# A change to a kernel

A Trainium2 kernel in Tile for eight cores. Each change is traced through the code before it is run; then its result is given, and at the end why.

## The inputs

From the reference program:

~~~python
D_MODEL = 1024
BATCH = 1
SEQ = 1024
DEPTH = 2
N_META = 16
BLOCK = 128
MLA_HEADS = 4
Q_LORA = 256
KV_LORA = 256
QK_NOPE = 128
QK_ROPE = 64
QK_HEAD = QK_NOPE + QK_ROPE
V_HEAD = 128
MLA_WIDTH = MLA_HEADS * V_HEAD
RET_HEADS = 4
RET_HEAD = 128
RET_WIDTH = RET_HEADS * RET_HEAD
MIX_WIDTH = MLA_WIDTH + RET_WIDTH
IN_SIZES = (Q_LORA, KV_LORA, QK_ROPE, RET_WIDTH, RET_WIDTH, RET_WIDTH, RET_WIDTH)
N_IN = sum(IN_SIZES)
D_FF = -(-(8 * D_MODEL) // (3 * 256)) * 256
ROPE_BASE = 10000.0
EPS = 1e-6
NEG_INF = -1e30
kernel_name = "hybrid_mla_retention_swiglu"
_drawn_inputs = setup_float32
def setup_float32(seed: int = 0) -> dict:
    key = jax.random.key(0)
    ks = jax.random.split(key, 20)
    def w(k, shape, fan_in):
        return jax.random.normal(k, shape, jnp.float32) * fan_in ** -0.5
    def gain(k, shape):
        return 1.0 + 0.02 * jax.random.normal(k, shape, jnp.float32)
    return {
        "x": jax.random.normal(ks[0], (BATCH, SEQ, D_MODEL), jnp.float32),
        "meta_tokens": jax.random.normal(ks[1], (N_META, D_MODEL), jnp.float32),
        "attn_norm_g": gain(ks[2], (DEPTH, D_MODEL)),
        "w_in": w(ks[3], (DEPTH, D_MODEL, N_IN), D_MODEL),
        "q_a_norm_g": gain(ks[4], (DEPTH, Q_LORA)),
        "w_q_b": w(ks[5], (DEPTH, Q_LORA, MLA_HEADS * QK_HEAD), Q_LORA),
        "kv_a_norm_g": gain(ks[6], (DEPTH, KV_LORA)),
        "w_kv_b": w(ks[7], (DEPTH, KV_LORA, MLA_HEADS * (QK_NOPE + V_HEAD)), KV_LORA),
        "q_norm_g": gain(ks[8], (DEPTH, QK_HEAD)),
        "k_norm_g": gain(ks[9], (DEPTH, QK_HEAD)),
        "mla_out_norm_g": gain(ks[10], (DEPTH, MLA_WIDTH)),
        "ret_norm_g": gain(ks[11], (DEPTH, RET_WIDTH)),
        "ret_norm_b": 0.02 * jax.random.normal(ks[12], (DEPTH, RET_WIDTH), jnp.float32),
        "w_out": w(ks[13], (DEPTH, MIX_WIDTH, D_MODEL), MIX_WIDTH),
        "ffn_norm_g": gain(ks[14], (DEPTH, D_MODEL)),
        "w_gate_up": w(ks[15], (DEPTH, D_MODEL, 2 * D_FF), D_MODEL),
        "w_down": w(ks[16], (DEPTH, D_FF, D_MODEL), D_FF),
    }
def setup_float32(seed=0):
    import zlib
    import numpy as np
    out = dict(_drawn_inputs(seed))
    spreads = {}
    factors = {'q_a_norm_g': 4.605,
     'q_norm_g': 4.995,
     'k_norm_g': 4.458,
     'mla_out_norm_g': 3.331,
     'ret_norm_g': 6.061,
     'ret_norm_b': 5.621,
     'ffn_norm_g': 3.393}
    for name, (base, spread) in spreads.items():
        noise = np.random.default_rng([zlib.crc32(name.encode()), seed]).standard_normal(out[name].shape)
        drawn = base * np.exp(spread * noise) if base else spread * noise
        out[name] = __import__('jax').numpy.asarray(drawn.astype(out[name].dtype))
    for name, factor in factors.items():
        out[name] = (out[name] * factor).astype(out[name].dtype)
    return out
def setup_inputs():
    return {k: jnp.asarray(v).astype(jnp.bfloat16) for k, v in setup_float32(0).items()}
~~~

## The kernel

This version passes the check below. Parts that the changes do not touch are left out, as marked.

~~~python
import ml_dtypes
import numpy as np
import concourse.bass as bass
import concourse.tile as tile
from concourse import mybir
F32 = mybir.dt.float32
BF = mybir.dt.bfloat16
FH = mybir.dt.float16
ACT = mybir.ActivationFunctionType
ALU = mybir.AluOpType
AX = mybir.AxisListType
ALL = ("core_a", "core_b", "hbm")
GROUPS = [list(range(8))]
T = 130
EPS = 1e-6
NEG = -1e30
def input_shard_spec():
    return {"x": (None, ALL, None), "meta_tokens": (ALL, None)}
def host_tables():
    gam = 1.0 - 2.0 ** (-5.0 - np.arange(4, dtype=np.float64))
    lg = np.log(gam)
    idx = np.arange(128, dtype=np.float64)
# ... lines 23 to 25 left out
    mask = np.zeros((8, 128, 1024), np.float32)
# ... lines 27 to 29 left out
    def ang(dim, pos):
        inv = (10000.0 ** (-np.arange(0, dim, 2, dtype=np.float32) / np.float32(dim))).astype(np.float32)
        return (pos.astype(np.float32)[:, None] * inv[None, :]).astype(np.float32)
    for c in range(8):
# ... lines 34 to 36 left out
        rope[c, :, 0] = np.tile(np.cos(am).T, (4, 1))
        rope[c, :, 1] = np.tile(np.sin(am).T, (4, 1))
        rope[c, :, 2] = np.tile(np.cos(ar).T, (2, 1))
        rope[c, :, 3] = np.tile(np.sin(ar).T, (2, 1))
        q = 128 * c + np.arange(128)
        mask[c] = np.where(q[:, None] >= np.arange(1024)[None], 0.0, NEG)
# ... lines 43 to 59 left out
    zeta = np.stack([np.exp((127 - idx) * lg[h]) * ks for h in range(4)], 1)
    zm = np.zeros((128, 4))
    zm[:16] = np.stack([np.exp((15 - np.arange(16)) * lg[h]) * ks for h in range(4)], 1)
    reph = np.zeros((128, 4, 128))
# ... lines 64 to 67 left out
    def rot(D, n):
        m = np.zeros((128, 128))
        for b in range(n):
            for i in range(D // 2):
                m[b * D + i, b * D + i + D // 2] = -1.0
                m[b * D + i + D // 2, b * D + i] = 1.0
        return m
# ... lines 75 to 88 left out
def kernel(tc, ins, outs):
    nc = tc.nc
    V, S, G, P, SY = nc.vector, nc.scalar, nc.gpsimd, nc.tensor, nc.sync
# ... lines 92 to 95 left out
    with ExitStack() as st:
        cp = st.enter_context(tc.sbuf_pool(name="cst", bufs=1))
        wp = st.enter_context(tc.sbuf_pool(name="wts", bufs=1))
        ap_ = st.enter_context(tc.sbuf_pool(name="act", bufs=1))
        pp = st.enter_context(tc.psum_pool(name="ps", bufs=1))
        def mm(shape=(128, 512), dt=F32, n=None):
            return pp.tile(list(shape), dt, name="mm", tag="mm", bufs=6)
        def big(shape, dt=F32):
            return pp.tile(list(shape), dt, name="big", tag="big", bufs=1)
        SH = {"kh16": ("x16", 2), "rv16": ("x16", 2), "qh16": ("x16", 2), "rk_": ("rn", 1), "rqn": ("rn", 1), "sqn": ("sqn", 1),
              "sqn2": ("sqn", 1), "xt": ("b2k", 2), "mt": ("b2k", 2), "sq": ("b2k", 2), "om": ("b2k", 2), "hT": ("hg", 1), "identf": ("on", 2),
              "sS0": ("aa", 1), "sS1": ("hg", 1)}
        def act(name, shape, dt, bufs=1):
            tag, bufs = SH.get(name, (name, bufs))
            return ap_.tile(list(shape), dt, name=name, tag=tag, bufs=bufs)
        def bc(ap, shape):
            return ap.to_broadcast(list(shape))
        st.enter_context(tc.manual_schedule(engines={mybir.EngineType.PE, mybir.EngineType.Activation, mybir.EngineType.DVE, mybir.EngineType.SP}))
        ones = cp.tile([128, 768], BF, name="ones")
        S.dma_start(out=ones[:], in_=tabs["ones"][:, :])
        xt = act("xt", [128, 1024], BF)
        SY.dma_start(out=xt[:], in_=ins["x"][0])
        dum = cp.tile([128, 512], BF, name="dum")
        V.memset(dum[:], 0.0)
        epsc = cp.tile([128, 2], F32, name="epsc")
        V.memset(epsc[:, 0:1], EPS)
        V.memset(epsc[:, 1:2], 192 * EPS)
        def warm(n):
            pw = mm([128, 512])
            for i in range(n):
                P.matmul(pw[:], dum[:, 0:128], dum[:], start=True, stop=True)
        ga1 = cp.tile([16, 128], BF, name="ga1")
        SY.dma_start(out=ga1[:], in_=ins["attn_norm_g"].rearrange("l (k p) -> (l k) p", p=128))
        mt = act("mt", [2, 1024], BF)
        S.dma_start(out=mt[:], in_=ins["meta_tokens"][:, :])
        S.preload_act_table_set("natural_log_exp_and_others")
        rope = cp.tile([128, 4, T], F32, name="rope")
        G.dma_start(out=rope[:].rearrange("p a t -> p (a t)"), in_=tabs["rope"][bass.ds(pid * 128, 128), :])
        ga2 = cp.tile([12, 256], BF, name="ga2")
        V.memset(ga2[:], 0.0)
        gb = cp.tile([40, 128], BF, name="gb")
        off = {"k_norm_g": 8, "q_norm_g": 10}
        S.dma_start(out=ga2[0:4, 0:128], in_=ins["kv_a_norm_g"].rearrange("l (k p) -> (l k) p", p=128))
        SY.dma_start(out=ga2[8:10, 0:192], in_=ins["k_norm_g"][:, :])
        mats = cp.tile([128, 640], FH, name="mats")
        S.dma_start(out=mats[:], in_=tabs["mats"][:, :])
        pc = cp.tile([128, 164], F32, name="pc")
        G.dma_start(out=pc[:], in_=tabs["percore"][bass.ds(pid * 128, 128), :])
        mask = cp.tile([128, 1024], BF, name="mask")
        G.dma_start(out=mask[:], in_=tabs["mask"][bass.ds(pid * 128, 128), :])
        S.dma_start(out=ga2[4:8, 0:128], in_=ins["q_a_norm_g"].rearrange("l (k p) -> (l k) p", p=128))
        S.dma_start(out=ga2[10:12, 0:192], in_=ins["q_norm_g"][:, :])
        cst = cp.tile([128, 1544], FH, name="cst")
# ... lines 149 to 153 left out
        ident = mats[:, 0:128]
# ... lines 155 to 160 left out
        reph = cst[:, 1032:1544]
        mmask, mdec = pc[:, 36:100], pc[:, 100:164]
        qrz = cp.tile([128, 4, T], FH, name="qrz")
        V.memset(qrz[:], 0.0)
        pmz2 = cp.tile([128, 2, 128], FH, name="pmz2")
        V.memset(pmz2[:], 0.0)
        qmz = cp.tile([128, 3, 4, 32], FH, name="qmz")
        V.memset(qmz[:], 0.0)
        sz = cp.tile([128, 2, 128], FH, name="sz")
        V.memset(sz[:], 0.0)
        mallv = cp.tile([128, 512], FH, name="mallv")
        G.memset(mallv[:], 0.0)
        mall = cp.tile([128, 2, 512], FH, name="mall")
        G.memset(mall[:], 0.0)
        zeta = cp.tile([128, 8], F32, name="zeta")
        diag = cp.tile([128, 36, 128], FH, name="diag")
        def gains(nm, g_, n, w_=1):
            gf = cp.tile([128, w_, n], F32, name=nm + "f")
            pg = mm([128, w_, n], BF)
            for i in range(w_):
                P.transpose(pg[:, i], g_[:, 128 * i:128 * i + 128], identb[0:n, 0:n])
            V.tensor_copy(out=gf[:], in_=pg[:])
            return gf[:].rearrange("p w n -> p (w n)")
        def diags(a, b):
            for i in range(a, b):
                V.tensor_scalar(diag[:, i, :], ident, pc[:, i:i + 1], None, op0=ALU.mult)
        h = cp.tile([128, 8, T], F32, name="h")
# ... lines 188 to 194 left out
        V.tensor_copy(out=h[:, 0:4, 0:128], in_=pst[0][:])
        S.copy(h[:, 4:8, 0:128], pst[1][:])
        V.tensor_copy(out=h[:, :, 128:130], in_=psm[:])
        GN = gains("ga1", ga1, 16)
        def ring(name, shape, tag="ring", bufs=7):
            return wp.tile(list(shape), BF, name=name, tag=tag, bufs=bufs)
        queue = []
        def wdma(out, in_):
            d = SY.dma_start(out=out, in_=in_)
            queue.append(d)
            if len(queue) > 3:
                tc.add_manual_dep(d.ins, queue[-4].ins.name, mybir.DependencyInfo(mybir.DependencyClass.Sync, mybir.DependencyReason.DATA),
                                  reason="bounded queue")
        def wload(l):
            w = {}
            win = ins["w_in"][l].rearrange("(k p) n -> p k n", p=128)
            wa = wp.tile([128, 8, 576], BF, name="wa", tag="wa", bufs=1)
            wdma(wa[:, :, 256:576], win[:, :, 256:576])
            wkv = wp.tile([128, 2, 1024], BF, name="wkv", tag="wkv", bufs=1)
            wdma(wkv[:], ins["w_kv_b"][l].rearrange("(k p) n -> p k n", p=128))
            wdma(wa[:, :, 0:256], win[:, :, 0:256])
            wq = wp.tile([128, 2, 768], BF, name="wq", tag="wq", bufs=1)
# ... lines 217 to 234 left out
        def fload(l, w):
            tags = {"g5": ("kt", 1), "g6": ("vu", 2), "g7": ("vu", 2), "d4": ("kt", 1)}
            wg = ins["w_gate_up"][l].rearrange("(k p) n -> p k n", p=128)
            for i in range(11):
                t = ring("wg%d" % i, [128, 8, 512], *tags.get("g%d" % i, ("ring", 7)))
                wdma(t[:, :, 0:256], wg[:, :, 256 * i:256 * i + 256])
                wdma(t[:, :, 256:512], wg[:, :, 2816 + 256 * i:2816 + 256 * i + 256])
                w["g%d" % i] = t
            wd = ins["w_down"][l].rearrange("(k p) n -> p k n", p=128)
            for i in range(6):
                n = 4 if i < 5 else 2
                t = ring("wd%d" % i, [128, 4, 1024], *tags.get("d%d" % i, ("ring", 7)))
                for k in range(0, n, 2):
                    wdma(t[:, k:k + 2, :], wd[:, 4 * i + k:4 * i + k + 2, :])
                w["d%d" % i] = t
        def powm(o, i, eps):
            S.activation(o, i, ACT.Ln, bias=epsc[:, 0:1] if eps == EPS else epsc[:, 1:2])
            S.activation(o, o, ACT.Exp, scale=-0.5)
        GRP = ((0, 3), (3, 3), (6, 2))
        class Norm:
            def __init__(self, gain, TT):
                self.gain, self.TT = gain, TT
                self.hg = act("hg", [128, 8, T], F32)
                self.sq = act("sq", [128, 8, T], BF)
                self.ps = None
            def feed(self, a, n):
                S.activation(self.sq[:, a:a + n, 0:self.TT], h[:, a:a + n, 0:self.TT], ACT.Square)
            def sums(self, a, n):
                if self.ps is None:
                    self.ps = mm([128, T])
                for k in range(a, a + n):
                    P.matmul(self.ps[:, 0:self.TT], o1024, self.sq[:, k, 0:self.TT], start=k == 0, stop=k == 7)
            def scale(self, a, n, eng):
                eng.tensor_tensor(self.hg[:, a:a + n, 0:self.TT], h[:, a:a + n, 0:self.TT],
                                bc(self.gain[:, a:a + n].unsqueeze(2), [128, n, self.TT]), op=ALU.mult)
            def finish(self):
                TT = self.TT
                warm(4)
                hn = act("hn", [128, 8, T], FH)
                rs = act("rs", [128, T], F32)
                powm(rs[:, 0:TT], self.ps[:, 0:TT], EPS)
                for a in range(0, 6, 2):
                    V.tensor_tensor(hn[:, a:a + 2, 0:TT], self.hg[:, a:a + 2, 0:TT],
                                    bc(rs[:, 0:TT].unsqueeze(1), [128, 2, TT]), op=ALU.mult)
                for k in (6, 7):
                    V.scalar_tensor_tensor(hn[:, k, 0:TT], h[:, k, 0:TT], self.gain[:, k:k + 1], rs[:, 0:TT], op0=ALU.mult, op1=ALU.mult)
                return hn
        def lin(ps, w, c0, n, src, t0, t1):
            for k in range(8):
                P.matmul(ps, w[:, k, c0:c0 + n], src[:, k, t0:t1], start=k == 0, stop=k == 7)
# ... lines 285 to 292 left out
        S.dma_start(out=cst[:], in_=tabs["cst"][:, :])
        for l in range(2):
            first = l == 0
            TQ = T if first else 128
            hn = na.finish()
            KT = wp.tile([128, 2, 8, 3, T], FH, name="KT", tag="kt", bufs=1)
            VA = wp.tile([128, 8, 512], FH, name="VA", tag="vu", bufs=2)
            UA = wp.tile([128, 8, 512], FH, name="UA", tag="vu", bufs=2)
            if first:
                dg = iter(range(0, 36, 4))
            def diag_step():
                if first:
                    i = next(dg, None)
                    if i is not None:
                        diags(i, i + 4)
            ko, qo = off["k_norm_g"], off["q_norm_g"]
            go, bo = off["ret_norm_g"] + 4 * l, off["ret_norm_b"] + 4 * l
            def two(t, j, TT):
                if isinstance(t, list):
                    return t[j][:, :, 0:TT]
                return t[:, j, 0:2 * T].rearrange("p (a t) -> p a t", a=2)[:, :, 0:TT]
            def linear(w_, nm_, TT, js, pb):
                for j in js:
                    for i in range(2):
                        lin(two(pb, j, TT)[:, i], w_[nm_], 256 * j + 128 * i, 128, hn, 0, TT)
# ... lines 318 to 323 left out
            rq_ = act("rq_", [128, T], F32)
            ksend = act("ksend", [128, 2, 3, T], FH)
            vsend = act("vsend", [128, 512], FH)
            msend = act("msend", [2, 2, 512], FH)
            mvsend = act("mvsend", [2, 512], FH)
            rk_ = act("rk_", [128, 4, T], F32)
            sqn = act("sqn", [128, 4, T], BF)
# ... lines 331 to 346 left out
            if first:
                V.tensor_copy(out=ga2[:, 192:256], in_=ga2[:, 128:192])
                GA = gains("ga2", ga2, 12, 2)
# ... lines 350 to 377 left out
            for k in range(2):
                V.scalar_tensor_tensor(cqn[:, k, 0:TQ], pcq[:, k, 0:TQ], GA[:, 4 + 2 * l + k:5 + 2 * l + k], rq_[:, 0:TQ],
                                       op0=ALU.mult, op1=ALU.mult)
            diag_step()
            pk = big([128, 2, 512])
            for j in range(2):
                for i in range(2):
                    hh = 2 * j + i
# ... lines 386 to 408 left out
            with tc.collective(replica_groups=GROUPS, shared_outs=[KT[:], VA[:], mallv[:]], sems=4, stream="kv") as cc:
# ... lines 410 to 416 left out
                for j in range(2):
                    cc.wait_inc(cc.sems[j], inc[j], acquire=[KT[:, j]])
                cc.wait_inc(cc.sems[3], i3, acquire=[mallv[:]])
                cc.wait_inc(cc.sems[2], inc[2], acquire=[VA[:]])
            pqr = mm([128, 2, T])
            for j in range(2):
                for k in range(2):
                    P.matmul(pqr[:, j, 0:TQ], w["q"][:, k, 512 + 128 * j:640 + 128 * j], cqn[:, k, 0:TQ], start=k == 0, stop=k == 1)
            S.activation(sqr[:, :, 0:TQ], pqr[:, :, 0:TQ], ACT.Square)
            pq = big([128, 2, 512])
            for j in range(2):
                for i in range(2):
                    hh = 2 * j + i
# ... lines 430 to 436 left out
            for j in range(2):
                S.copy(kh16[:, 2 * j:2 * j + 2, :], two(prk, j, T))
            def rot(src, j, TT):
                pr = mm([128, 2, T])
                for i in range(2):
                    P.matmul(pr[:, i, 0:TT], r128T, src[:, 2 * j + i, 0:TT], start=True, stop=True)
                return pr
            def rope_out(o, ps, pr, j, TT, eng):
                t1 = act("t1", [128, 2, T], F32, bufs=2)
                t2 = act("t2", [128, 2, T], F32, bufs=2)
                V.tensor_tensor(t1[:, :, 0:TT], ps, bc(rope[:, 2:3, 0:TT], [128, 2, TT]), op=ALU.mult)
                V.tensor_tensor(t2[:, :, 0:TT], pr[:, :, 0:TT], bc(rope[:, 3:4, 0:TT], [128, 2, TT]), op=ALU.mult)
                eng.tensor_tensor(o[:, 2 * j:2 * j + 2, 0:TT], t1[:, :, 0:TT], t2[:, :, 0:TT], op=ALU.add)
# ... lines 450 to 468 left out
            linear(w, "rv", T, (1,), prv)
            S.copy(rv16[:, 2:4, :], two(prv, 1, T))
            diag_step()
            diag_step()
            kz = act("kz", [128, 4, 128], FH)
            rv = act("rv", [128, 4, 128], FH)
            pkt = mm([128, 4, 128], FH)
            for i in range(4):
                P.transpose(pkt[:, i, :], kh[:, i, 0:128], ident)
            if first:
                V.tensor_copy(out=zeta[:], in_=cst[:, 1024:1032])
            V.tensor_tensor(kz[:], pkt[:], bc(zeta[:, 0:4].unsqueeze(2), [128, 4, 128]), op=ALU.mult)
            pv2 = mm([128, 4, 128], FH)
            for i in range(4):
                P.transpose(pv2[:, i, :], rv16[:, i, 0:128], ident)
            S.copy(rv[:], pv2[:])
            pm = mm([2, 8, 128], FH)
            for i in range(4):
                P.transpose(pm[:, i, :], kh[:, i, 128:130], ident)
                P.transpose(pm[:, 4 + i, :], rv16[:, i, 128:130], ident)
            pu = mm([128, 4, 128])
            for i in range(4):
                P.matmul(pu[:, i, :], kz[:, i, :], rv[:, i, :], start=True, stop=True)
            usend = act("usend", [128, 512], FH)
            S.copy(usend[:], pu[:].rearrange("p a f -> p (a f)"))
            S.copy(msend[:].rearrange("p a f -> p (a f)"), pm[:].rearrange("p a f -> p (a f)"))
            with tc.collective(replica_groups=GROUPS, shared_outs=[mall[:], UA[:]], sems=2, stream="u") as cc:
                i1 = cc.remote_dma_broadcast_einops(mall[0:16].rearrange("p a f -> p (a f)"), msend[:].rearrange("p a f -> p (a f)"),
                                                    remote_sem=cc.sems[0], repeat="R p f -> S (R p) f")
                i2 = cc.remote_dma_broadcast_einops(UA[:], usend[:], remote_sem=cc.sems[1], repeat="R p f -> S p R f")
                cc.wait_inc(cc.sems[0], i1, acquire=[mall[:]])
                cc.wait_inc(cc.sems[1], i2, acquire=[UA[:]])
            fload(l, w)
            diag_step()
            prt = mm([128, 2, T])
            for j in range(2):
# ... lines 505 to 513 left out
            if first:
                GB = gains("gb", gb, 40)
# ... lines 516 to 520 left out
            def rq_lin(j):
                ps = mm([128, 2, T])
                for i in range(2):
                    lin(ps[:, i, 0:TQ], w["rq"], 256 * j + 128 * i, 128, hn, 0, TQ)
                S.copy(qh16[:, 2 * j:2 * j + 2, 0:TQ], ps[:, :, 0:TQ])
            def rq_rot(j):
                pr = rot(qh16, j, TQ)
                t1 = act("t1", [128, 2, T], F32, bufs=2)
                t2 = act("t2", [128, 2, T], F32, bufs=2)
                V.tensor_tensor(t1[:, :, 0:TQ], qh16[:, 2 * j:2 * j + 2, 0:TQ], bc(rope[:, 2:3, 0:TQ], [128, 2, TQ]), op=ALU.mult)
                V.tensor_tensor(t2[:, :, 0:TQ], pr[:, :, 0:TQ], bc(rope[:, 3:4, 0:TQ], [128, 2, TQ]), op=ALU.mult)
                V.tensor_tensor(qh[:, 2 * j:2 * j + 2, 0:TQ], t1[:, :, 0:TQ], t2[:, :, 0:TQ], op=ALU.add)
                G.tensor_tensor(qx[:, 2 * j:2 * j + 2], qh[:, 2 * j:2 * j + 2, 0:128], xi.rearrange("p (h t) -> p h t", h=4)[:, 2 * j:2 * j + 2],
                                op=ALU.mult)
            def rg_lin(j):
                ps = mm([128, 2, T])
                for i in range(2):
                    lin(ps[:, i, 0:TQ], w["rg"], 256 * j + 128 * i, 128, hn, 0, TQ)
                V.tensor_scalar(sg[:, 2 * j:2 * j + 2, 0:TQ], ps[:, :, 0:TQ], -40.0, None, op0=ALU.max)
            def silu_gate(j):
                th = act("th", [128, 2, T], F32, bufs=2)
                sj = sg[:, 2 * j:2 * j + 2, 0:TQ]
                S.activation(th[:, :, 0:TQ], sj, ACT.Exp, scale=-1.0)
                S.activation(th[:, :, 0:TQ], th[:, :, 0:TQ], ACT.Ln, bias=1.0)
                S.activation(th[:, :, 0:TQ], th[:, :, 0:TQ], ACT.Exp, scale=-1.0)
                G.tensor_tensor(sj, th[:, :, 0:TQ], sj, op=ALU.mult)
                G.tensor_tensor(sgb[:, 2 * j:2 * j + 2, 0:TQ], sj, bc(GB[:, bo + 2 * j:bo + 2 * j + 2].unsqueeze(2), [128, 2, TQ]), op=ALU.mult)
                G.tensor_tensor(sj, sj, bc(GB[:, go + 2 * j:go + 2 * j + 2].unsqueeze(2), [128, 2, TQ]), op=ALU.mult)
            def inner():
                psr = mm([128, 4, 128])
                for i in range(4):
                    P.matmul(psr[:, i, :], kh[:, i, 0:128], qh[:, i, 0:128], start=True, stop=True)
                V.tensor_tensor(srt[:], psr[:], dec.rearrange("p (h t) -> p h t", h=4), op=ALU.mult)
# ... lines 554 to 562 left out
            def metascores():
                psm_ = mm([128, 4, 16])
                for hh in range(4):
                    P.matmul(psm_[:, hh, :], qn[:, hh, 0:128], KT[:, hh // 2, :, hh % 2, 128:130], start=True, stop=False)
                    P.matmul(psm_[:, hh, :], qrz[:, hh, 0:128], KT[:, hh // 2, :, 2, 128:130], start=False, stop=True)
                V.tensor_reduce(mx[:], psm_[:], axis=AX.X, op=ALU.max)
                S.copy(smm[:], psm_[:])
            def scores(hh):
                pS = big([128, 1024])
                for a in range(2):
                    P.matmul(pS[:, 512 * a:512 * a + 512], qn[:, hh, 0:128], KT[:, hh // 2, 4 * a:4 * a + 4, hh % 2, 0:128], start=True, stop=False)
                    P.matmul(pS[:, 512 * a:512 * a + 512], qrz[:, hh, 0:128], KT[:, hh // 2, 4 * a:4 * a + 4, 2, 0:128], start=False, stop=True)
                mh = act("mh", [128, 1], F32, bufs=2)
                sS = act("sS%d" % (hh % 2), [128, 1024], F32)
                V.tensor_tensor_reduce(out=sS[:], in0=pS[:], in1=mask[:], scale=1.0, scalar=mx[:, hh:hh + 1], op0=ALU.add, op1=ALU.max,
                                       accum_out=mh[:])
                V.tensor_scalar(nb[:, hh:hh + 1], mh[:], -sc, None, op0=ALU.mult)
                hd["S", hh] = sS
            def probs(hh):
                pr_ = act("pr_", [128, 1024], FH, bufs=2)
                S.activation(pr_[:], hd["S", hh][:], ACT.Exp, bias=nb[:, hh:hh + 1], scale=sc, accum_out=ssum[:, hh:hh + 1])
                S.activation(pmz2[:, hh % 2, 0:16], smm[:, hh, :], ACT.Exp, bias=nb[:, hh:hh + 1], scale=sc, accum_out=ssum[:, 4 + hh:5 + hh])
                s_ = ssum[:, hh:hh + 1]
                hd["P", hh] = pr_
            def turn(hh):
                pT = mm([128, 8, 128], FH)
                for i in range(8):
                    P.transpose(pT[:, i, :], hd["P", hh][:, 128 * i:128 * i + 128], ident)
                P.transpose(hd["X"][:, hh, :], pmz2[:, hh % 2, :], ident)
                pt = act("pt", [128, 8, 128], FH, bufs=2)
                V.tensor_copy(out=pt[:], in_=pT[:])
                ptm = act("ptm", [128, 128], FH, bufs=2)
                V.tensor_copy(out=ptm[:], in_=hd["X"][:, hh, :])
                hd["T", hh] = (pt, ptm)
            def values(hh):
                pt, ptm = hd["T", hh]
                po = hd["O"][:, hh, :]
                P.matmul(po, ptm[:], mallv[:, 128 * hh:128 * hh + 128], start=True, stop=False)
                for i in range(8):
                    P.matmul(po, pt[:, i, :], VA[:, i, 128 * hh:128 * hh + 128], start=False, stop=i == 7)
            def rms_rows(po_, l2, ss, nm):
                junk = act("osq", [128, 128], BF)
                S.activation(junk[:], po_, ACT.Square, scale=128.0 ** -0.5, accum_out=ss)
                S.activation(ss, ss, ACT.Ln, bias=l2)
                S.activation(ss, ss, ACT.Exp, scale=-0.5)
                o = act(nm, [128, 128], FH, bufs=2)
                V.tensor_scalar(o[:], po_, ss, None, op0=ALU.mult)
                return o
            def onorm(hh):
                s_ = ssum[:, hh:hh + 1]
                V.tensor_tensor(s_, s_, ssum[:, 4 + hh:5 + hh], op=ALU.add)
                V.tensor_scalar(oss[:, 4 + hh:5 + hh], s_, s_, EPS, op0=ALU.mult, op1=ALU.mult)
                hd["N", hh] = rms_rows(hd["O"][:, hh, :], oss[:, 4 + hh:5 + hh], oss[:, hh:hh + 1], "on")
            def yout(hh):
                P.transpose(hd["X"][:, 4 + hh, :], hd["N", hh][:], ident)
                S.activation(y[:, hh, 0:128], hd["X"][:, 4 + hh, :], ACT.Copy, scale=GB[:, mo + hh:mo + hh + 1])
            def stack(src, nm):
                ps = mm([128, 128])
                for hh in range(4):
                    P.matmul(ps[:], reph[:, 128 * hh:128 * hh + 128], src[:, 128 * hh:128 * hh + 128], start=hh == 0, stop=hh == 3)
                b = act(nm, [128, 128], FH)
                V.tensor_copy(out=b[:], in_=ps[:])
                return b
            def gnorm(po_, nh, nm):
                st_ = act("gst", [128, 4, 6], F32)
                mv = act("gmv", [128, 4, 2], F32)
# ... lines 629 to 633 left out
                V.scalar_tensor_tensor(mv[:, 0:nh, 0], mv[:, 0:nh, 0], -1.0, mv[:, 0:nh, 1], op0=ALU.mult, op1=ALU.mult)
                o = act(nm, [128, 4, 128], FH)
                for i in range(nh):
                    S.activation(o[:, i, :], po_[:, i, :], ACT.Identity, scale=mv[:, i, 1:2], bias=mv[:, i, 0:1])
                return o
            def metastate():
                kmz = act("kmz", [128, 4, 128], FH)
                for i in range(4):
                    V.tensor_scalar(kmz[:, i, :], mall[:, 0, 128 * i:128 * i + 128], zeta[:, 4 + i:5 + i], None, op0=ALU.mult)
                pu0 = mm([128, 4, 128])
                for i in range(4):
                    P.matmul(pu0[:, i, :], kmz[:, i, :], mall[:, 1, 128 * i:128 * i + 128], start=True, stop=True)
                u0 = act("u0", [128, 4, 128], FH)
                S.copy(u0[:], pu0[:])
                return u0
            def state(u0):
                pst_ = mm([128, 4, 128])
                for i in range(4):
                    P.matmul(pst_[:, i, :], diag[:, i, :], u0[:, i, :], start=True, stop=False)
                    for c in range(8):
                        P.matmul(pst_[:, i, :], diag[:, 4 * c + 4 + i, :], UA[:, c, 128 * i:128 * i + 128], start=False, stop=c == 7)
                sst = act("sst", [128, 4, 128], FH)
                S.copy(sst[:], pst_[:])
                return sst
            def cross(sst):
                por = mm([128, 4, 128])
                for i in range(4):
                    P.matmul(por[:, i, :], srt[:, i, :], rv[:, i, :], start=True, stop=False)
                    P.matmul(por[:, i, :], qx[:, i, :], sst[:, i, :], start=False, stop=True)
                return gnorm(por, 4, "orn")
            def yret(orn):
                prT = mm([128, 4, 128], FH)
                for i in range(4):
                    P.transpose(prT[:, i, :], orn[:, i, :], ident)
                tt = act("tt", [128, 4, 128], F32)
                V.tensor_tensor(tt[:], prT[:], sg[:, :, 0:128], op=ALU.mult)
                V.tensor_tensor(y[:, 4:8, 0:128], tt[:], sgb[:, :, 0:128], op=ALU.add)
            def mq_scores():
                for i, src in enumerate((qn, qrz, qh)):
                    G.tensor_copy(out=qmz[:, i, :, 0:2], in_=src[:, :, 128:130])
                qm = [qmz[:, i].rearrange("p h i -> p (h i)") for i in range(3)]
                pm_ = mm([128, 4, 16])
                for hh in range(4):
                    P.matmul(pm_[:, hh, :], qm[0], KT[:, hh // 2, :, hh % 2, 128:130], start=True, stop=False)
                    P.matmul(pm_[:, hh, :], qm[1], KT[:, hh // 2, :, 2, 128:130], start=False, stop=True)
                smq = act("smq", [128, 64], F32)
                mq = act("mq", [128, 2], F32)
                V.tensor_tensor(smq[:], pm_[:].rearrange("p h k -> p (h k)"), mmask, op=ALU.add)
                V.tensor_reduce(mq[:, 0:1], smq[:], axis=AX.X, op=ALU.max)
                V.tensor_scalar(mq[:, 1:2], mq[:, 0:1], -sc, None, op0=ALU.mult)
                sume = act("sume", [128, 3], F32)
                S.activation(sz[:, 0, 0:64], smq[:], ACT.Exp, bias=mq[:, 1:2], scale=sc, accum_out=sume[:, 0:1])
                V.tensor_scalar(sume[:, 1:2], sume[:, 0:1], sume[:, 0:1], EPS, op0=ALU.mult, op1=ALU.mult)
                hd["vst"] = stack(mallv, "vst")
                return qm, sume
            def mq_ret(qm):
                pkm = mm([128, 4, 128], FH)
                for i in range(4):
                    P.transpose(pkm[:, i, :], mall[:, 0, 128 * i:128 * i + 128], ident)
                kmT = act("kmT", [128, 4, 16], FH)
                V.tensor_copy(out=kmT[:], in_=pkm[:, :, 0:16])
                hd["rst"] = stack(mall[:, 1], "rst")
                prm = mm([128, 64])
                P.matmul(prm[:], qm[2], kmT[:].rearrange("p h k -> p (h k)"), start=True, stop=True)
                V.tensor_tensor(sz[:, 1, 0:64], prm[:], mdec, op=ALU.mult)
            def mq_out():
                pzt = mm([128, 2, 128], FH)
                for i in range(2):
                    P.transpose(pzt[:, i, :], sz[:, i, :], ident)
                szt = act("szt", [128, 2, 128], FH)
                V.tensor_copy(out=szt[:], in_=pzt[:])
                pom = mm([128, 2, 128])
                P.matmul(pom[:, 0, :], szt[:, 0, :], hd["vst"][:], start=True, stop=True)
                P.matmul(pom[:, 1, :], szt[:, 1, :], hd["rst"][:], start=True, stop=True)
                return pom
            def mq_norm(pom, sume):
                onm = rms_rows(pom[:, 0, :], sume[:, 1:2], sume[:, 2:3], "onm")
                orm = gnorm(pom[:, 1:2, :], 1, "orm")
                return onm, orm
            def mq_y(onm, orm):
                pmT = mm([128, 2, 128], FH)
                P.transpose(pmT[:, 0, :], onm[:], ident)
                P.transpose(pmT[:, 1, :], orm[:, 0, :], ident)
                v0 = pmT[:, 0, :].rearrange("p (h i) -> p h i", h=4)
                v1 = pmT[:, 1, :].rearrange("p (h i) -> p h i", h=4)
                V.tensor_tensor(y[:, 0:4, 128:130], v0[:, :, 0:2], bc(GB[:, mo:mo + 4].unsqueeze(2), [128, 4, 2]), op=ALU.mult)
                tm = act("tm", [128, 4, 2], F32)
                V.tensor_tensor(tm[:], v1[:, :, 0:2], sg[:, :, 128:130], op=ALU.mult)
                V.tensor_tensor(y[:, 4:8, 128:130], tm[:], sgb[:, :, 128:130], op=ALU.add)
            metascores()
            scores(0)
            rq_lin(0)
            rq_lin(1)
            rq_rot(0)
            rq_rot(1)
            probs(0)
            scores(1)
            diag_step()
            hd["X"] = mm([128, 8, 128], FH)
            hd["O"] = mm([128, 4, 128])
            turn(0)
            rg_lin(0)
            probs(1)
            scores(2)
            values(0)
            onorm(0)
            silu_gate(0)
            turn(1)
            rg_lin(1)
            inner()
            probs(2)
            scores(3)
            values(1)
            yout(0)
            onorm(1)
            silu_gate(1)
            if first:
                qm, sume = mq_scores()
            turn(2)
            probs(3)
            u0 = metastate()
            values(2)
            yout(1)
            onorm(2)
            if first:
                mq_ret(qm)
            sst = state(u0)
            turn(3)
            values(3)
            if first:
                pom = mq_out()
            orn = cross(sst)
            yout(2)
            onorm(3)
            if first:
                onm, orm = mq_norm(pom, sume)
            yret(orn)
            if first:
                mq_y(onm, orm)
            def acc3():
                return [mm([128, 3, T]) for g in range(3)]
            nf = Norm(GB[:, off["ffn_norm_g"] + 8 * l:off["ffn_norm_g"] + 8 * l + 8], TQ)
            pg3 = acc3()
            def wout(ks, gs=(0, 1, 2)):
                for g in gs:
                    o0, n = GRP[g]
                    for k in ks:
                        for i in range(n):
                            oc = o0 + i
                            wt = w["o0"][:, k - 4] if k >= 4 else w["o1"][:, k]
                            P.matmul(pg3[g][:, i, 0:TQ], wt[:, 128 * oc:128 * oc + 128], y[:, k, 0:TQ], start=k == 4 and i == 0,
                                     stop=k == 3 and i == n - 1)
            wout((4, 5, 6, 7))
            wout((0, 1, 2))
            yout(3)
            warm(2)
            for g, (o0, n) in enumerate(GRP):
                wout((3,), (g,))
                V.tensor_tensor(h[:, o0:o0 + n, 0:TQ], h[:, o0:o0 + n, 0:TQ], pg3[g][:, 0:n, 0:TQ], op=ALU.add)
# ... lines 793 to 812 left out
            if first:
                pre = S.preload_act_table_set("natural_log_exp_and_others")
                tc.add_manual_dep(pre.ins, last_tanh.ins.name, mybir.DependencyInfo(mybir.DependencyClass.NoSync, mybir.DependencyReason.DATA),
# ... lines 816 to 819 left out
                def down(g, ks):
                    o0, n = GRP[g]
                    for k in ks:
                        for i in range(n):
                            P.matmul(pg3[g][:, i, :], w["d%d" % (k // 4)][:, k % 4, 128 * (o0 + i):128 * (o0 + i) + 128], aa[:, k, :],
                                     start=k == 0 and i == 0, stop=k == 21 and i == n - 1)
# ... lines 826 to 840 left out
        V.tensor_copy(out=identf[:], in_=identb)
# ... lines 842 to 848 left out
        ev = [wp.tile([128, 2, 8, 256], BF, name="ev0", tag="wa", bufs=1), wp.tile([128, 2, 8, 256], BF, name="ev1", tag="vu", bufs=2)]
        om = act("om", [128, 4, 256], BF)
        def down2(q, ks):
            for k in ks:
                P.matmul(pd[q], aa[:, k, 0:128], w["d%d" % (k // 4)][:, k % 4, 256 * q:256 * q + 256], start=k == 0, stop=k == 21)
# ... lines 854 to 860 left out
        with tc.collective(replica_groups=GROUPS, shared_outs=evs, sems=4, stream="o") as cc:
            inc = [cc.remote_dma_broadcast_einops(evs[q], om[:, q, :], remote_sem=cc.sems[q], repeat="R p f -> S p R f") for q in range(4)]
            for q in range(4):
                cc.wait_inc(cc.sems[q], inc[q], acquire=[evs[q]])
        for q in range(4):
            SY.dma_start(out=out[0].rearrange("(r p) f -> p r f", p=128)[:, :, 256 * q:256 * q + 256], in_=evs[q])
~~~

## The check

Each version is built for the chip and then run in the instruction-level simulator with its race detector on. The run must end, and the outputs must be finite and agree with the reference within bounds. A version can fail by a data race, a semaphore race, a deadlock, NaN or inf, wrong values, a read of memory that it has not written, or a refusal by the build. The simulator fills memory that was never written with NaN and refuses most reads of bytes that still belong to an earlier tile. Tile gives a tile its slot at its first write; tiles of one tag take their slots in the order in which the code first writes them, while other ready work may be reordered; a deadlock over slots is found when the kernel is built.

## Change 1, to the kernel above

~~~diff
--- before.py
+++ after.py
@@ -99,9 +99,7 @@
         ap_ = st.enter_context(tc.sbuf_pool(name="act", bufs=1))
         pp = st.enter_context(tc.psum_pool(name="ps", bufs=1))
         def mm(shape=(128, 512), dt=F32, n=None):
-            return pp.tile(list(shape), dt, name="mm", tag="mm", bufs=6)
-        def big(shape, dt=F32):
-            return pp.tile(list(shape), dt, name="big", tag="big", bufs=1)
+            return pp.tile(list(shape), dt, name="mm", tag="mm", bufs=8)
         SH = {"kh16": ("x16", 2), "rv16": ("x16", 2), "qh16": ("x16", 2), "rk_": ("rn", 1), "rqn": ("rn", 1), "sqn": ("sqn", 1),
               "sqn2": ("sqn", 1), "xt": ("b2k", 2), "mt": ("b2k", 2), "sq": ("b2k", 2), "om": ("b2k", 2), "hT": ("hg", 1), "identf": ("on", 2),
               "sS0": ("aa", 1), "sS1": ("hg", 1)}
@@ -170,8 +168,6 @@
         V.memset(sz[:], 0.0)
         mallv = cp.tile([128, 512], FH, name="mallv")
         G.memset(mallv[:], 0.0)
-        mall = cp.tile([128, 2, 512], FH, name="mall")
-        G.memset(mall[:], 0.0)
         zeta = cp.tile([128, 8], F32, name="zeta")
         diag = cp.tile([128, 36, 128], FH, name="diag")
         def gains(nm, g_, n, w_=1):
@@ -297,7 +293,7 @@
             hn = na.finish()
             KT = wp.tile([128, 2, 8, 3, T], FH, name="KT", tag="kt", bufs=1)
             VA = wp.tile([128, 8, 512], FH, name="VA", tag="vu", bufs=2)
-            UA = wp.tile([128, 8, 512], FH, name="UA", tag="vu", bufs=2)
+            UA = wp.tile([128, 8, 528], FH, name="UA", tag="vu", bufs=2)
             if first:
                 dg = iter(range(0, 36, 4))
             def diag_step():
@@ -324,7 +320,6 @@
             rq_ = act("rq_", [128, T], F32)
             ksend = act("ksend", [128, 2, 3, T], FH)
             vsend = act("vsend", [128, 512], FH)
-            msend = act("msend", [2, 2, 512], FH)
             mvsend = act("mvsend", [2, 512], FH)
             rk_ = act("rk_", [128, 4, T], F32)
             sqn = act("sqn", [128, 4, T], BF)
@@ -379,7 +374,7 @@
                 V.scalar_tensor_tensor(cqn[:, k, 0:TQ], pcq[:, k, 0:TQ], GA[:, 4 + 2 * l + k:5 + 2 * l + k], rq_[:, 0:TQ],
                                        op0=ALU.mult, op1=ALU.mult)
             diag_step()
-            pk = big([128, 2, 512])
+            pk = [mm([128, 2, T]), mm([128, 2, T])]
             for j in range(2):
                 for i in range(2):
                     hh = 2 * j + i
@@ -423,7 +418,7 @@
                 for k in range(2):
                     P.matmul(pqr[:, j, 0:TQ], w["q"][:, k, 512 + 128 * j:640 + 128 * j], cqn[:, k, 0:TQ], start=k == 0, stop=k == 1)
             S.activation(sqr[:, :, 0:TQ], pqr[:, :, 0:TQ], ACT.Square)
-            pq = big([128, 2, 512])
+            pq = [mm([128, 2, T]), mm([128, 2, T])]
             for j in range(2):
                 for i in range(2):
                     hh = 2 * j + i
@@ -470,6 +465,9 @@
             S.copy(rv16[:, 2:4, :], two(prv, 1, T))
             diag_step()
             diag_step()
+            usend = act("usend", [128, 528], FH)
+            for i, src in enumerate((kh, rv16)):
+                G.tensor_copy(out=usend[:, 512 + 8 * i:520 + 8 * i].rearrange("p (h t) -> p h t", h=4), in_=src[:, :, 128:130])
             kz = act("kz", [128, 4, 128], FH)
             rv = act("rv", [128, 4, 128], FH)
             pkt = mm([128, 4, 128], FH)
@@ -482,22 +480,13 @@
             for i in range(4):
                 P.transpose(pv2[:, i, :], rv16[:, i, 0:128], ident)
             S.copy(rv[:], pv2[:])
-            pm = mm([2, 8, 128], FH)
-            for i in range(4):
-                P.transpose(pm[:, i, :], kh[:, i, 128:130], ident)
-                P.transpose(pm[:, 4 + i, :], rv16[:, i, 128:130], ident)
             pu = mm([128, 4, 128])
             for i in range(4):
                 P.matmul(pu[:, i, :], kz[:, i, :], rv[:, i, :], start=True, stop=True)
-            usend = act("usend", [128, 512], FH)
-            S.copy(usend[:], pu[:].rearrange("p a f -> p (a f)"))
-            S.copy(msend[:].rearrange("p a f -> p (a f)"), pm[:].rearrange("p a f -> p (a f)"))
-            with tc.collective(replica_groups=GROUPS, shared_outs=[mall[:], UA[:]], sems=2, stream="u") as cc:
-                i1 = cc.remote_dma_broadcast_einops(mall[0:16].rearrange("p a f -> p (a f)"), msend[:].rearrange("p a f -> p (a f)"),
-                                                    remote_sem=cc.sems[0], repeat="R p f -> S (R p) f")
-                i2 = cc.remote_dma_broadcast_einops(UA[:], usend[:], remote_sem=cc.sems[1], repeat="R p f -> S p R f")
-                cc.wait_inc(cc.sems[0], i1, acquire=[mall[:]])
-                cc.wait_inc(cc.sems[1], i2, acquire=[UA[:]])
+            S.copy(usend[:, 0:512], pu[:].rearrange("p a f -> p (a f)"))
+            with tc.collective(replica_groups=GROUPS, shared_outs=[UA[:]], sems=1, stream="u") as cc:
+                i2 = cc.remote_dma_broadcast_einops(UA[:], usend[:], remote_sem=cc.sems[0], repeat="R p f -> S p R f")
+                cc.wait_inc(cc.sems[0], i2, acquire=[UA[:]])
             fload(l, w)
             diag_step()
             prt = mm([128, 2, T])
@@ -522,7 +511,7 @@
                 ps = mm([128, 2, T])
                 for i in range(2):
                     lin(ps[:, i, 0:TQ], w["rq"], 256 * j + 128 * i, 128, hn, 0, TQ)
-                S.copy(qh16[:, 2 * j:2 * j + 2, 0:TQ], ps[:, :, 0:TQ])
+                V.tensor_copy(out=qh16[:, 2 * j:2 * j + 2, 0:TQ], in_=ps[:, :, 0:TQ])
             def rq_rot(j):
                 pr = rot(qh16, j, TQ)
                 t1 = act("t1", [128, 2, T], F32, bufs=2)
@@ -568,15 +557,15 @@
                 V.tensor_reduce(mx[:], psm_[:], axis=AX.X, op=ALU.max)
                 S.copy(smm[:], psm_[:])
             def scores(hh):
-                pS = big([128, 1024])
+                mh = act("mh", [128, 2], F32, bufs=2)
+                sS = act("sS%d" % (hh % 2), [128, 1024], F32)
                 for a in range(2):
-                    P.matmul(pS[:, 512 * a:512 * a + 512], qn[:, hh, 0:128], KT[:, hh // 2, 4 * a:4 * a + 4, hh % 2, 0:128], start=True, stop=False)
-                    P.matmul(pS[:, 512 * a:512 * a + 512], qrz[:, hh, 0:128], KT[:, hh // 2, 4 * a:4 * a + 4, 2, 0:128], start=False, stop=True)
-                mh = act("mh", [128, 1], F32, bufs=2)
-                sS = act("sS%d" % (hh % 2), [128, 1024], F32)
-                V.tensor_tensor_reduce(out=sS[:], in0=pS[:], in1=mask[:], scale=1.0, scalar=mx[:, hh:hh + 1], op0=ALU.add, op1=ALU.max,
-                                       accum_out=mh[:])
-                V.tensor_scalar(nb[:, hh:hh + 1], mh[:], -sc, None, op0=ALU.mult)
+                    pS = mm([128, 512])
+                    P.matmul(pS[:], qn[:, hh, 0:128], KT[:, hh // 2, 4 * a:4 * a + 4, hh % 2, 0:128], start=True, stop=False)
+                    P.matmul(pS[:], qrz[:, hh, 0:128], KT[:, hh // 2, 4 * a:4 * a + 4, 2, 0:128], start=False, stop=True)
+                    V.tensor_tensor_reduce(out=sS[:, 512 * a:512 * a + 512], in0=pS[:], in1=mask[:, 512 * a:512 * a + 512], scale=1.0,
+                                           scalar=mh[:, 0:1] if a else mx[:, hh:hh + 1], op0=ALU.add, op1=ALU.max, accum_out=mh[:, a:a + 1])
+                V.tensor_scalar(nb[:, hh:hh + 1], mh[:, 1:2], -sc, None, op0=ALU.mult)
                 hd["S", hh] = sS
             def probs(hh):
                 pr_ = act("pr_", [128, 1024], FH, bufs=2)
@@ -616,10 +605,10 @@
             def yout(hh):
                 P.transpose(hd["X"][:, 4 + hh, :], hd["N", hh][:], ident)
                 S.activation(y[:, hh, 0:128], hd["X"][:, 4 + hh, :], ACT.Copy, scale=GB[:, mo + hh:mo + hh + 1])
-            def stack(src, nm):
+            def stack(src, nm, n=128):
                 ps = mm([128, 128])
                 for hh in range(4):
-                    P.matmul(ps[:], reph[:, 128 * hh:128 * hh + 128], src[:, 128 * hh:128 * hh + 128], start=hh == 0, stop=hh == 3)
+                    P.matmul(ps[:], reph[0:n, 128 * hh:128 * hh + 128], src[0:n, 128 * hh:128 * hh + 128], start=hh == 0, stop=hh == 3)
                 b = act(nm, [128, 128], FH)
                 V.tensor_copy(out=b[:], in_=ps[:])
                 return b
@@ -636,13 +625,24 @@
                 for i in range(nh):
                     S.activation(o[:, i, :], po_[:, i, :], ACT.Identity, scale=mv[:, i, 1:2], bias=mv[:, i, 0:1])
                 return o
+            def metatok():
+                um = act("um", [128, 2, 4, 16], FH)
+                for i in range(2):
+                    V.tensor_copy(out=um[:, i].rearrange("p h (r t) -> p h r t", r=8),
+                                  in_=UA[:, :, 512 + 8 * i:520 + 8 * i].rearrange("p r (h t) -> p h r t", h=4))
+                pmt = mm([16, 8, 128], FH)
+                for i in range(8):
+                    P.transpose(pmt[:, i, :], um[:, i // 4, i % 4, :], ident)
+                kmz = act("kmz", [16, 4, 128], FH)
+                rvm = act("rvm", [16, 512], FH)
+                V.tensor_tensor(kmz[:], pmt[:, 0:4, :], bc(zeta[0:16, 4:8].unsqueeze(2), [16, 4, 128]), op=ALU.mult)
+                S.copy(rvm[:], pmt[:, 4:8, :].rearrange("p a f -> p (a f)"))
+                hd["um"], hd["kmz"], hd["rvm"] = um, kmz, rvm
             def metastate():
-                kmz = act("kmz", [128, 4, 128], FH)
-                for i in range(4):
-                    V.tensor_scalar(kmz[:, i, :], mall[:, 0, 128 * i:128 * i + 128], zeta[:, 4 + i:5 + i], None, op0=ALU.mult)
+                kmz, rvm = hd["kmz"], hd["rvm"]
                 pu0 = mm([128, 4, 128])
                 for i in range(4):
-                    P.matmul(pu0[:, i, :], kmz[:, i, :], mall[:, 1, 128 * i:128 * i + 128], start=True, stop=True)
+                    P.matmul(pu0[:, i, :], kmz[:, i, :], rvm[:, 128 * i:128 * i + 128], start=True, stop=True)
                 u0 = act("u0", [128, 4, 128], FH)
                 S.copy(u0[:], pu0[:])
                 return u0
@@ -687,14 +687,9 @@
                 hd["vst"] = stack(mallv, "vst")
                 return qm, sume
             def mq_ret(qm):
-                pkm = mm([128, 4, 128], FH)
-                for i in range(4):
-                    P.transpose(pkm[:, i, :], mall[:, 0, 128 * i:128 * i + 128], ident)
-                kmT = act("kmT", [128, 4, 16], FH)
-                V.tensor_copy(out=kmT[:], in_=pkm[:, :, 0:16])
-                hd["rst"] = stack(mall[:, 1], "rst")
+                hd["rst"] = stack(hd["rvm"], "rst", 16)
                 prm = mm([128, 64])
-                P.matmul(prm[:], qm[2], kmT[:].rearrange("p h k -> p (h k)"), start=True, stop=True)
+                P.matmul(prm[:], qm[2], hd["um"][:, 0].rearrange("p h k -> p (h k)"), start=True, stop=True)
                 V.tensor_tensor(sz[:, 1, 0:64], prm[:], mdec, op=ALU.mult)
             def mq_out():
                 pzt = mm([128, 2, 128], FH)
@@ -720,53 +715,67 @@
                 tm = act("tm", [128, 4, 2], F32)
                 V.tensor_tensor(tm[:], v1[:, :, 0:2], sg[:, :, 128:130], op=ALU.mult)
                 V.tensor_tensor(y[:, 4:8, 128:130], tm[:], sgb[:, :, 128:130], op=ALU.add)
+            if not first:
+                rq_lin(0)
+                rq_lin(1)
+                rq_rot(0)
+                rq_rot(1)
+                rg_lin(0)
+                silu_gate(0)
+            hd["X"] = mm([128, 8, 128], FH)
+            hd["O"] = mm([128, 4, 128])
             metascores()
             scores(0)
-            rq_lin(0)
-            rq_lin(1)
-            rq_rot(0)
-            rq_rot(1)
+            if first:
+                rq_lin(0)
+                rq_lin(1)
+            scores(1)
             probs(0)
-            scores(1)
+            if first:
+                rq_rot(0)
+                rq_rot(1)
+                rg_lin(0)
+            else:
+                rg_lin(1)
+                inner()
+            turn(0)
             diag_step()
-            hd["X"] = mm([128, 8, 128], FH)
-            hd["O"] = mm([128, 4, 128])
-            turn(0)
-            rg_lin(0)
+            if first:
+                silu_gate(0)
+            scores(2)
             probs(1)
-            scores(2)
             values(0)
+            if first:
+                qm, sume = mq_scores()
+                rg_lin(1)
+                inner()
             onorm(0)
-            silu_gate(0)
             turn(1)
-            rg_lin(1)
-            inner()
+            silu_gate(1)
+            metatok()
+            scores(3)
             probs(2)
-            scores(3)
             values(1)
             yout(0)
+            u0 = metastate()
             onorm(1)
-            silu_gate(1)
-            if first:
-                qm, sume = mq_scores()
             turn(2)
-            probs(3)
-            u0 = metastate()
-            values(2)
-            yout(1)
-            onorm(2)
             if first:
                 mq_ret(qm)
             sst = state(u0)
-            turn(3)
-            values(3)
+            probs(3)
+            values(2)
             if first:
                 pom = mq_out()
             orn = cross(sst)
+            yout(1)
+            turn(3)
+            onorm(2)
+            if first:
+                onm, orm = mq_norm(pom, sume)
+            values(3)
+            onorm(3)
             yout(2)
-            onorm(3)
-            if first:
-                onm, orm = mq_norm(pom, sume)
             yret(orn)
             if first:
                 mq_y(onm, orm)
@@ -781,10 +790,10 @@
                         for i in range(n):
                             oc = o0 + i
                             wt = w["o0"][:, k - 4] if k >= 4 else w["o1"][:, k]
-                            P.matmul(pg3[g][:, i, 0:TQ], wt[:, 128 * oc:128 * oc + 128], y[:, k, 0:TQ], start=k == 4 and i == 0,
+                            P.matmul(pg3[g][:, i, 0:TQ], wt[:, 128 * oc:128 * oc + 128], y[:, k, 0:TQ], start=k == 0 and i == 0,
                                      stop=k == 3 and i == n - 1)
+            wout((0, 1, 2))
             wout((4, 5, 6, 7))
-            wout((0, 1, 2))
             yout(3)
             warm(2)
             for g, (o0, n) in enumerate(GRP):
~~~

### Trace

1. The diff in order.
   - `mm` goes from 6 to 8 bufs; `big` goes.
   - `mall` and its memset go; UA becomes [128,8,528] in tag `vu`; `msend` goes.
   - `pk` and `pq` become lists of two `mm` tiles [128,2,T].
   - `usend` becomes [128,528] and Pool fills columns 512:528.
   - The `pm` transposes go; collective "u" has one transfer and one semaphore.
   - `rq_lin` copies on VectorE.
   - `scores` takes one bank per half and chains the maximum through `mh[:, 0:1]`.
   - `stack` gains `n`; `metatok` is new; `metastate` and `mq_ret` read `um`, `kmz`, `rvm`.
   - The call order changes, and `wout` starts at k == 0.

2. PSUM space. Before: six `mm` banks plus `big` of 4096 bytes, two banks, total 8. After: 8 × 2 KiB = 16 KiB, which is all there is per partition. `pk[j]` is 2·130·4 = 1040 bytes, `pS` 2048, `pmt` 8·128·2 = 2048. Each fits one bank, as the Trainium skill requires of a matmul output.

3. Do the list-valued `pk` and `pq` fit their users? `two` has `if isinstance(t, list): return t[j][:, :, 0:TT]`. The lines after `hh = 2 * j + i` are left out, as are any other users of `big`; nothing printed still names it.

4. Can the shared tag now run dry? In the old program `pk`, `pq` and `pS` took turns in the one `big` slot, so the predecessor could be released before PE passed the next one's first write. Other live tiles never needed more than six. One `big` user becomes at most two banks, so six plus two is eight. During attention the long holders are X (first written in `turn(0)`, last read in `yout(3)`), O (`values(0)` to `onorm(3)`) and, in layer 0, `pom`. A `scores` call adds two, giving five or fewer. At `wout`, X plus three `pg3` banks plus one `warm` bank is five. Each transient bank has its reader in the same function. No cycle forms.

5. Do the other tags survive the new order?
   - `sS0` (tag `aa`, one slot): `scores(2)` needs `probs(0)`, emitted earlier. `sS1` (tag `hg`): `scores(3)` needs `probs(1)`, also earlier.
   - `on`, two slots: N2 needs `yout(0)`, N3 needs `yout(1)`; both precede `onorm(2)`.
   - `pr_`: `probs(2)` needs `turn(0)`, `probs(3)` needs `turn(1)`.
   - `pt`: `turn(2)` needs `values(0)`, `turn(3)` needs `values(1)`.
   - `pmz2[:, hh % 2]` follows the same pattern as `pr_`.
   - `x16` keeps the order kh16, rv16, qh16; the Pool read of `rv16` only adds a reader.

   Each of these slot waits therefore points backward in program order.

6. Is the chained maximum a stale read? At a = 0 the scalar is `mx` and `accum_out` is `mh[:, 0:1]`; at a = 1 the scalar is `mh[:, 0:1]`, written by the preceding VectorE instruction. The Trainium skill warns that the pipeline drain does not protect such a read without a semaphore. Here both operands are slices of one tile, so the tracked read-after-write gets its wait, just as the old `V.tensor_scalar(nb..., mh[:]...)` read a fresh accumulator. Values: column 1 = max(max(mx, half 0), half 1), the former maximum, and `nb` reads `mh[:, 1:2]`. The two halves fill `sS` columns 0:512 and 512:1024 before `probs`.

7. Metadata layout through the collective. With i = 0, `kh[:, :, 128:130]` lands in columns 512:520 as (h t); with i = 1, `rv16` lands in 520:528. ScalarE writes 0:512. All 528 columns are written before the broadcast, which reads the whole tile. Both Pool operands are SBUF. Each rank fills UA[:, R, 0:528], so eight ranks cover all 8·528 columns. `wait_inc` acquires all of UA, with the increment taken from its own transfer; nothing still waits for the removed one.

8. `metatok`. The input view for i = 0 has steps h 2, r 528, t 1; the output has h 16, r 2, t 1: a partition dim and three free dims. Entry k = 2r + t: r = 0 gives 0,1; r = 3 gives 6,7; r = 7 gives 14,15. The old `mall` row was (R p) with two rows per rank, the same number. `um[:, 0]` is [d, h, k], which is what `kmT` held. Transposing [128,16] gives [16,128]; i = 0..3 are keys, 4..7 values. Element type is FH throughout, and each output of 128 two-byte slots is even and aligned.

9. Are the shortened operands equivalent? `zeta[0:16, 4:8]` holds the nonzero rows of `zm`, copied earlier in layer 0. Contraction now runs over 16 rows; the old rows 16..127 of `mall` were zero. `reph[0:16]` with `rvm[0:16]` drops only products with zero. VectorE and ScalarE both read the `pmt` bank, a collision hazard in the Trainium skill; it is one tile, and Tile serializes two engines on a bank within a tensor.

10. Definitions before reads. `metatok` precedes `metastate` and `mq_ret`. In layer 0 `rq_rot` precedes `mq_scores` and `inner`; in layer 1 both precede `metascores`, and `inner` follows. `rg_lin(j)` precedes `silu_gate(j)` in either branch. `mq_scores` makes `vst`, `mq_ret` makes `rst`, and `mq_out` follows both. `diag_step` is still called once in this stretch, before `state`, so the count of nine groups is unchanged.

11. `wout` flags. `wout((0, 1, 2))` now comes first, and in each bank the first matmul is k = 0, i = 0 with start. That clears the bank's bits, so i = 1 and 2 overwrite; k = 1, 2, then 4..7, then 3 add; stop is at k = 3. `y[:, 2]` comes from `yout(2)`, rows 4..7 from `yret`, columns 128:130 from `mq_y`, all earlier. `o1` serves k < 4 as before.

12. SBUF. Removed: `mall` 2048, `msend` 2048, `kmT` 128. Added: `vu` 2·256, `usend` 32, `um` 256, `rvm` 1024, and a few bytes of `mh`. The total falls.

13. SP loads. `fload` still needs VA, UA and KT free for g5 to g7; their last readers are attention work, which does not need those weights. The wait on "u" moves forward to `metatok`, but its send depends only on earlier work.

14. Weighing. No printed line yields a fault. The riskiest new access is the repacking of UA columns 512:528 in `metatok`; `cc.wait_inc(cc.sems[0], i2, acquire=[UA[:]])` together with the two Pool copies into `usend` closes it. What remains is the left-out users of `pk` and `pq`, and slot pressure in unseen stretches. The forecast is a pass.

Verdict before the run: it passes the check (chance of passing: 83 in 100).

### Result

The version passed the check.

## Why change 1 passed

A near version read memory that it had not written, or went out of bounds:

~~~text
concourse.bass_interp.WorkerFailure: Worker process crashed during simulation: 1 (exit code 1), 2 (exit code 1), 4 (exit code 1), 5 (exit code 1), 6 (exit code 1), 7 (exit code 1), 8 (exit code 1)
Worker 1 raised RuntimeError: Attempt to read data for sbuf tensor diag_155 (id: 25) accessed memory that's uninitialized
(The other workers' errors are in this exception's `raised`, and on stderr.)
~~~

From that version to this one:

~~~diff
--- before.py
+++ after.py
@@ -740,4 +740,5 @@
                 inner()
             turn(0)
+            diag_step()
             if first:
                 silu_gate(0)
~~~

The place that could most easily break is the fill of `diag`. It has 36 blocks, written only through `diag_step`, four per call from `dg = iter(range(0, 36, 4))`: nine groups, so nine calls are needed. `state` reads them all: `diag[:, i, :]` for blocks 0 to 3 and `diag[:, 4 * c + 4 + i, :]` up to 32 to 35 at c = 7.

The reordering moves one of these calls. In the passing kernel it stood between `scores(1)` and `hd["X"] = mm(...)`; here `diag_step()` follows `turn(0)`, still before `sst = state(u0)`. Five calls are printed; the rest are in left-out lines.

The near version differs by that one line alone and died with "Attempt to read data for sbuf tensor diag_155" on uninitialized memory. The message names the tensor but not the instruction. The likely reader is `state` in layer 0, whose last unfilled group, with one call too few, would be blocks 32 to 35. It follows that the calls elsewhere fall short of nine and this one completes them.

The rule, a read of SBUF never written can be refused, as in the near version, comes from the check and the message. What a chip would compute from such bytes was not run.

The trace in hindsight. The forecast was right. Step 10 decided it: `diag_step` "is still called once in this stretch, before `state`". That the total is nine rested on left-out calls, since only five are printed; the near version's run supports it. Step 14 ranked the `UA` repack in `metatok` as riskiest and did not name `diag`.

Step 4 is false in "Each transient bank has its reader in the same function": `warm` fills `pw` with no reader, and `rot` returns `pr` for its caller to read.

Step 3 left the users of `pk` and `pq` open; the pass settles that they build and run correctly. The slot doubt of step 14 is settled too: the build found no deadlock.

To carry over. When a reordering moves calls that consume a shared iterator to fill a table, count the calls left before the first reader of the whole table against the number of groups.
